# A change to a kernel

A Trainium2 kernel in raw Bass. Each change is traced through the code before it is run; then its result is given, and at the end why.

## The inputs

From the reference program:

~~~python
D_MODEL = 1024
BATCH = 1
SEQ = 512
DEPTH = 4
N_MIXERS = 3
EXPAND = 2
D_INNER = EXPAND * D_MODEL
CONF_KERNEL = 31
SHORT_KERNEL = 3
FOX_HEADS = 16
FOX_HEAD_DIM = D_INNER // FOX_HEADS
Q_BLOCK = 128
NORM_EPS = 1e-6
N_A = (DEPTH + 2) // 3
N_B = (DEPTH + 1) // 3
N_C = DEPTH // 3
DEPTH_2 = 1
HEAD_DIM = 64
N_HEADS_A = 8
N_IDX_HEADS = 8
IDX_DIM = 32
TOPK_TOKENS = 256
N_HEADS_B = 8
N_KV_GROUPS_B = 2
HEADS_PER_GROUP = N_HEADS_B // N_KV_GROUPS_B
CMP_BLOCK = 32
CMP_STRIDE = 16
CMP_HIDDEN = 128
SLC_BLOCK = 64
N_SLC_BLOCKS = 16
WINDOW = 512
FORCED_SCORE = 1.0e4
N_BUCKETS = 32
MAX_DISTANCE = 128
D_FF = 4 * D_MODEL
Q_BLOCK_A = 128
Q_BLOCK_B = 64
EPS = 1e-6
W_QA = N_HEADS_A * HEAD_DIM
W_KA = HEAD_DIM
W_VA = HEAD_DIM
W_QI = N_IDX_HEADS * IDX_DIM
W_KI = IDX_DIM
W_WI = N_IDX_HEADS
W_QB = N_HEADS_B * HEAD_DIM
W_KVB = 6 * N_KV_GROUPS_B * HEAD_DIM
W_GB = 3 * N_HEADS_B
W_GATE = 2 * D_MODEL
_drawn_inputs = setup_inputs
def setup_inputs(seed=0):
    out = dict(first_inputs(seed))
    for name, value in second_inputs(seed + 1).items():
        if name != "x":
            out[name + "_2"] = value
    return out
def setup_inputs(seed=0):
    import zlib
    import numpy as np
    out = dict(_drawn_inputs(seed))
    spreads = {}
    factors = {'a_conv_b': 3.935,
     'a_ln_b': 7.112,
     'b_q_norm': 3.692,
     'b_k_norm': 4.119,
     'norm_mix_2': 5.909,
     'cmp_pe_k_2': 8.0,
     'cmp_pe_v_2': 4.081,
     'norm_mlp_2': 3.504,
     'norm_final_2': 2.719}
    for name, (base, spread) in spreads.items():
        noise = np.random.default_rng([zlib.crc32(name.encode()), seed]).standard_normal(out[name].shape)
        drawn = base * np.exp(spread * noise) if base else spread * noise
        out[name] = __import__('jax').numpy.asarray(drawn.astype(out[name].dtype))
    for name, factor in factors.items():
        out[name] = (out[name] * factor).astype(out[name].dtype)
    return out
~~~

## The kernel

This version passes the check below. Parts that the changes do not touch are left out, as marked.

~~~python
from contextlib import ExitStack
import numpy as np
import concourse.bass as bass
from concourse import mybir
ALU = mybir.AluOpType
ACT = mybir.ActivationFunctionType
F32 = mybir.dt.float32
F32R = mybir.dt.float32r
P = 128
T = 512
NB = T // P
D = 1024
KD = D // P
E = 2048
KE = E // P
EPS = 1e-6
NEG = -1e30
TAPS = 31
PAD = TAPS - 1
UW = T + PAD
# ... lines 21 to 25 left out
        self.sem, self.n, self.at = sem, 0, {}
# ... lines 27 to 29 left out
    def then_inc(self, signal, *key, by=1):
        if self.ins is not None:
            self.ins.then_inc(signal.sem, by)
            return
        assert key not in signal.at, key
        signal.n += by
        signal.at[key] = signal.n
class Engine:
    def __init__(self, e):
        self.e, self.seen = e, {}
    def wait_ge(self, signal, *key):
        if self.e is not None and self.seen.get(signal, 0) < signal.at[key]:
            self.seen[signal] = signal.at[key]
            self.e.wait_ge(signal.sem, signal.at[key])
    def mm(self, o, l, r, first, last):
        return Op(None if self.e is None else self.e.matmul(o, l, r, start=first, stop=last, skip_group_check=True))
# ... lines 46 to 80 left out
def build_program(nc, x, a_norm, a_w_in, a_conv_w, a_conv_b, a_ln_g, a_ln_b, a_w_out, b_norm,
# ... lines 82 to 85 left out
    with ctx:
# ... lines 87 to 115 left out
        banks = [ctx.enter_context(nc.psum_tensor(f"ps{i}", [P, T], F32)) for i in range(8)]
# ... lines 117 to 157 left out
        def wide(w, c0, used):
            specs.append(("wide", w, c0, used))
        def deep(w, k0, *c0, used):
            specs.append(("deep", w, (c0, k0), used))
        a_gate, a_val, a_z = sig("a_gate"), sig("a_val"), sig("a_z")
        p_mm, p_out = sig("p_mm"), sig("p_out")
        b_f, b_z, b_v, b_p = sig("b_f"), sig("b_z"), sig("b_v"), sig("b_p")
        c_g = sig("c_g")
        s_g, s_tok, s_br = sig("s_g"), sig("s_tok"), sig("s_br")
        f_g = sig("f_g")
        FIRST_A = [0, 0]
        def layer_a_chunks(j):
            FIRST_A[j] = len(specs)
            for i in range(KE):
                cols(a_w_in[j], (i * P, P), (E + i * P, P), used=(a_val, j, i))
            for i in range(KE // 2):
                cols(a_w_in[j], (2 * E + 256 * i, 256), used=(a_z, j, 2 * i + 1))
# ... lines 175 to 177 left out
        cols(b_w_in[0], (4 * E, 16), (3 * E, 112), used=(b_f, "gemm"))
        for i in range(KE // 2):
            cols(b_w_in[0], (3 * E + 256 * i, 256), used=(b_z, 2 * i + 1))
        for h in range(16):
# ... lines 182 to 184 left out
            cols(b_w_in[0], (h * P, P), (E + h * P, P), used=(b_p, h, 1))
        pairs(b_w_out[0], 1, KE)
        FIRST_C = len(specs)
        for i in range(KE):
            cols(c_w_in[0], (2 * E + i * P, P), (i * P, P), used=(c_g, i, 1))
            cols(c_w_in[0], (E + i * P, P), (3 * E + i * P, P), used=(c_g, i, 3))
# ... lines 191 to 207 left out
        for quad in range(2):
            wide(w_branch_a[0], 512 * quad, used=(s_br, quad, 0, 3))
            wide(w_branch_b[0], 512 * quad, used=(s_br, quad, 1, 3))
        pairs(w_out[0], 4, KD)
        FIRST_F = len(specs)
        for i in range(16):
            cols(w_mlp_in[0], (256 * i, 256), used=(f_g, 2 * i + 1))
# ... lines 215 to 233 left out
        def load_chunk(sp, i):
# ... lines 235 to 239 left out
            if kind in ("in", "deep"):
# ... lines 241 to 245 left out
                for n, (c0, width) in enumerate(runs):
                    sp.dma(dst[:, :, o:o + width], src[:, :, c0:c0 + width]).then_inc(
# ... lines 248 to 250 left out
                sp.dma(slot.rearrange("p (k c) -> p k c", k=2), src[:, what:what + 2, :]).then_inc(
                    w_landed[i % 2], i, -1, by=16)
            else:
                sp.dma(slot.rearrange("p (k c) -> p k c", k=4), src[:, :, what:what + 512]).then_inc(
                    w_landed[i % 2], i, -1, by=16)
        def split_hi(act, i):
            if i < len(specs):
                for n, (r, h) in enumerate(zip(halves(WR, i), halves(WH, i))):
                    act.wait_ge(w_landed[i % 2], i, -1)
                    if i >= 2:
                        act.wait_ge(*specs[i - 2][3])
                    act.act(h, r, ACT.Copy).then_inc(w_hi, i, n)
        def split_lo(pool, i):
            if i < len(specs):
                for n, (r, h, l) in enumerate(zip(halves(WR, i), halves(WH, i), halves(WL, i))):
                    pool.wait_ge(w_hi, i, n)
                    pool.tt(l, r, h, ALU.subtract).then_inc(w_lo, i, n)
# ... lines 268 to 274 stand in the diff
                wait_h(pe, gen, k)
# ... lines 276 to 281 stand in the diff
            for n in range(2):
                pe.wait_ge(w_lo, i, n)
            for kk in range(4):
                k = 4 * part + kk
                wait_h(pe, gen, k)
                wh, wl = halves(WH, i)[kk // 2][:, kk % 2, :], halves(WL, i)[kk // 2][:, kk % 2, :]
                pe.mm(o, hs(HH, k, sl), wh, k == 0, False)
                pe.mm(o, hs(HH, k, sl), wl, False, False)
                op = pe.mm(o, hs(HL, k, sl), wh, False, k == 7)
            return op
        rs_dve, rs_act = sig("rs_dve"), sig("rs_act")
        def rsqrt_vector(dve, name, src, n, scale):
            v, s, y, a, b, c, r = (small(n, name, i) for i in range(7))
            dve.ts(v, src, scale, EPS, ALU.mult, ALU.add).then_inc(rs_dve, name, "v")
            dve.wait_ge(rs_act, name)
            dve.reciprocal(y, s).then_inc(rs_dve, name, "y")
            newton(dve, name, v, y, a, b, c, r)
# ... lines 299 to 317 left out
        def column_sums(pe, o, tile, first, last):
            for tb in range(NB):
                op = pe.mm(o[:, tb:tb + 1], tile[:, tb * P:(tb + 1) * P], ones[:, 0:1], first and tb == 0, last)
# ... lines 321 to 375 left out
        TILES = {0: KE, 1: KE, 2: KE, 3: KE, 4: KD, 5: 32}
# ... lines 377 to 422 left out
        def project_tensor(pe, p, first):
            nk, c0 = TILES[p], first
            def add(k, n):
                i, s = c0 + k // 2, k % 8
# ... lines 427 to 431 left out
            def wait_tile(k):
                pe.wait_ge(w_lo, c0 + k // 2, k % 2)
# ... lines 434 to 436 left out
                for n in range(8):
                    if k == 0:
                        wait_bank(pe, p, n)
                    op = add(k, n)
                op.then_inc(p_mm, p, k)
            wait_tile(nk - 2)
            for n in range(8):
                add(nk - 2, n)
                wait_tile(nk - 1)
                add(nk - 1, n).then_inc(p_out, p, n)
                if p in (2, 5) and n:
                    sum_square(pe, p // 2, n - 1)
            if p in (2, 5):
                sum_square(pe, p // 2, 7)
        def part_scalar(act, p, k, src, wait_h_free):
            s = k % 8
# ... lines 453 to 459 stand in the diff
            eng.tt(hs(HL, k % 8), src, hs(HH, k % 8), ALU.subtract).then_inc(p_lov if k % 2 else p_lop, p, k)
        def add_x(dve, p, n):
            dve.wait_ge(p_out, p, n)
            dve.tt(xs(n), xs(n), banks[n][:, :], ALU.add).then_inc(x_new, p, n)
        def scaled_vector(dve, p, gen, g):
            for n in range(8):
                add_x(dve, p, n)
                if 1 <= n < 6:
                    scale_vector(dve, gen, g, n - 1)
            for k in (5, 6, 7):
                scale_vector(dve, gen, g, k)
        x_in, small_in, consts = sig("x_in"), sig("small_in"), sig("consts")
        xt_made, vec_turned = sig("xt_made"), sig("vec_turned")
        vec_v, vec_a = sig("vec_v"), sig("vec_a")
        bias_mm, bias_sb, bias_out, tab_neg = sig("bias_mm"), sig("bias_sb"), sig("bias_out"), sig("tab_neg")
        XIN = ar(0, NB * D)
# ... lines 476 to 554 left out
        def setup_scalar(act):
            for k in range(KD):
                square(act, 0, k)
                if k == 3:
                    split_hi(act, 0)
        def vectors_scalar(act):
            for j in range(2):
                act.wait_ge(vec_turned, "c", j)
                act.act(CW[:, j * 496:(j + 1) * 496], banks[5 + j][:, 0:496], ACT.Copy).then_inc(vec_a, j)
        a_sig, a_u, a_zs = sig("a_sig"), sig("a_u"), sig("a_zs")
        a_diag, a_init_p, a_init_a, a_tap, a_ev = (sig(n) for n in ("a_diag", "a_init_p", "a_init_a", "a_tap", "a_ev"))
        a_prod, a_add, a_turn, a_mom = sig("a_prod"), sig("a_add"), sig("a_turn"), sig("a_mom")
        a_agg, a_mr, a_rb, a_mb = sig("a_agg"), sig("a_mr"), sig("a_rb"), sig("a_mb")
        a_ln, a_silu, a_out = sig("a_ln"), sig("a_silu"), sig("a_out")
        U = [ar(i * UW, UW) for i in range(KE)]
        AZ = [ar(KE * UW + i * T) for i in range(KE)]
        A0 = KE * (UW + T)
        SIG = [ar(A0 + i * T) for i in range(2)]
        ACC = [ar(A0 + (2 + i) * T) for i in range(2)]
        PROD = [ar(A0 + (4 + i) * T) for i in range(4)] + SQS + DGS[:1]
        RING = len(PROD)
        REST = DGS[1]
# ... lines 577 to 583 stand in the diff
        BY_PE = [(i, k) for i in PE_BEGINS for k in (PAD, PAD - 1)]
        POOLED = sorted(POOL_TAPS)
        Z_LATE = 3
        def conv_plan():
            taps = {i: list(range(POOL_TAPS.get(i, 0), LAST_TAP[i] + 1)) for i in CHAIN}
            adds = {i: list(range(PAD)) if POOL_TAPS[i] == PAD else list(range(1, POOL_TAPS[i])) + [PAD] for i in POOLED}
            plan, begun, open_, ended, done, turned, pooled = [], 0, [], {}, {}, [], []
            for slot in range(2 * KE + 1):
                rest = slot == 2 * KE
                at = {"begin": [], "tap": [], "evac": [], "start": [], "add": [], "turn": [], "moments": []}
                at["moments"] = plan[-1]["turn"] if plan else []
                ripe = sorted((i for i in done if done[i] + 1 < slot and i not in turned), key=lambda i: done[i])
                at["turn"] = ripe[:1]
                turned += at["turn"]
                for i in CHAIN:
                    if ended.get(i) == slot - 1:
                        at["evac"].append(i)
                        if i not in POOL_TAPS:
                            done[i] = slot
# ... lines 603 to 614 stand in the diff
                        i = two[n % len(two)]
                        at["tap"].append((i, taps[i].pop(0)))
# ... lines 617 to 628 stand in the diff
                        if not adds[i]:
                            done[i] = slot
                plan.append(at)
            assert begun == len(CHAIN) and not any(taps.values()) and not any(adds.values())
            late = [i for i in CHAIN if ended[i] == 2 * KE]
            return plan, late, [i for i in range(KE) if i not in turned]
        PLAN, LATE_EVAC, LATE_TURN = conv_plan()
        ADDS = [key for at in PLAN for key in at["add"]]
        RING_OF = {key: n for n, key in enumerate(key for key in ADDS if key[1] < PAD)}
        KEY_OF = {n: key for key, n in RING_OF.items()}
        TURN_BANK = {i: 3 for at in PLAN for i in at["turn"]}
        TURN_BANK.update((i, (2, 3)[n % 2]) for n, i in enumerate(LATE_TURN))
        TURNS = [i for at in PLAN for i in at["turn"]] + LATE_TURN
        def conv_w(j, k, i):
            return CW[:, j * 496 + k * 16 + i:j * 496 + k * 16 + i + 1]
        def a_vec(name, j, i):
            return vb[name][:, 16 * j + i:16 * j + i + 1]
# ... lines 646 to 649 left out
        def wait_conv(eng, j, i):
            if i in POOL_TAPS:
# ... lines 652 to 664 left out
        def turn_u(pe, j, i):
# ... lines 666 to 669 left out
                pe.wait_ge(a_mom, j, before[-1], NB - 1)
            elif TURN_BANK[i] == 2:
                pe.wait_ge(a_zs, j, KE - Z_LATE - 1)
            elif j:
                pe.wait_ge(x_new, 2, 3)
            for tb in range(NB):
                op = pe.turn(b[:, tb * P:(tb + 1) * P], U[i][:, PAD + tb * P:PAD + (tb + 1) * P], ident[:, :])
            op.then_inc(a_turn, j, i)
        def moments(dve, j, i):
            dve.wait_ge(a_turn, j, i)
            for tb in range(NB):
                o = (tb * KE + i) * 6
                dve.bn_stats(ST[:, o:o + 6], banks[TURN_BANK[i]][:, tb * P:(tb + 1) * P]).then_inc(a_mom, j, i, tb)
        def z_tensor(pe, j, n):
            if n >= 3:
                pe.wait_ge(a_zs, j, n - 3)
                if n == KE - 1 and LATE_TURN:
# ... lines 687 to 693 stand in the diff
            if j == 0:
                biases_tensor(pe)
            for slot in range(2 * KE + 1):
                if slot < KE:
                    if slot >= 2:
                        pe.wait_ge(a_u, j, slot - 2)
                    gemm(pe, c0 + slot, 1, banks[2 * slot % 3][:, :], gen).then_inc(a_gate, j, slot)
                    if slot:
                        pe.wait_ge(a_sig, j, slot - 1)
                    gemm(pe, c0 + slot, 0, banks[(2 * slot + 1) % 3][:, :], gen).then_inc(a_val, j, slot)
                elif slot < 2 * KE - Z_LATE:
                    z_tensor(pe, j, slot - KE)
                for i in PLAN[slot]["begin"]:
                    if i in PE_BEGINS:
                        pe.wait_ge(a_u, j, i)
                        wait_chain_bank(pe, j, i)
                        for k in (PAD, PAD - 1):
                            pe.wait_ge(a_diag, j, i, k)
                            pe.mm(chain_bank(i)[:, :], DIAG[BY_PE.index((i, k)) % 5], U[i][:, k:k + T], k == PAD,
                                  k < PAD).then_inc(a_init_p, j, i, k)
                for i in PLAN[slot]["turn"]:
                    turn_u(pe, j, i)
# ... lines 716 to 727 stand in the diff
            r = mean_square_vector(dve, j)
            dve.wait_ge(rs_dve, ("ms", j), "r")
            diagonal(dve, ("norm", j), 0, r)
            if j == 0:
                vectors_vector(dve)
            normalise_vector(dve, j)
            if j == 0:
                biases_vector(dve)
            dve.wait_ge(consts, "a_pads", j)
            for slot in range(2 * KE + 1):
                if slot < KE:
                    dve.wait_ge(a_sig, j, slot)
                    dve.wait_ge(a_val, j, slot)
                    dve.tt(U[slot][:, PAD:], banks[(2 * slot + 1) % 3][:, :], SIG[slot % 2], ALU.mult).then_inc(
                        a_u, j, slot)
                for i in PLAN[slot]["moments"]:
                    moments(dve, j, i)
                for i, k in PLAN[slot]["tap"]:
                    b = chain_bank(i)[:, :]
                    if k > POOL_TAPS.get(i, 0):
                        dve.wait_ge(a_tap, j, i, k - 1)
                    else:
                        if i in PE_BEGINS:
                            dve.wait_ge(a_init_p, j, i, PAD - 1)
# ... lines 752 to 771 left out
            def centre(i):
                u = U[i][:, PAD:]
# ... lines 774 to 776 left out
            for i in range(KE + 2):
                if i < KE:
                    u = U[i][:, PAD:]
# ... lines 780 to 783 left out
                if 1 <= i <= KE:
                    u = U[i - 1][:, PAD:]
                    dve.wait_ge(a_silu, j, i - 1)
                    dve.wait_ge(a_zs, j, i - 1)
                    dve.tt(u, u, AZ[i - 1], ALU.mult).then_inc(a_out, j, i - 1)
                if 1 <= i < KE:
                    centre(i)
                if i % 2 and i >= 3:
                    part_low(dve, 3 * j, i - 2, U[i - 2][:, PAD:])
            scaled_vector(dve, 3 * j, 3 * j + 1, va["norm_mix" if j else "b_norm"])
        def diagonals_scalar(act, j, i):
            for k in (PAD, PAD - 1):
                n = BY_PE.index((i, k))
                if n >= 5:
                    act.wait_ge(a_init_p, j, *BY_PE[n - 5])
                act.act(DIAG[n % 5], ident[:, :], ACT.Copy, scale=conv_w(j, k, i)).then_inc(a_diag, j, i, k)
        def evacuate_scalar(act, j, i):
            act.wait_ge(a_tap, j, i, LAST_TAP[i])
            o = REST if i in POOL_TAPS else U[i][:, PAD:]
            act.act(o, chain_bank(i)[:, :], ACT.Identity, bias=a_vec("conv_b", j, i)).then_inc(a_ev, j, i)
        def conv_scalar(act, j, at):
            for i in at["begin"]:
                n = CHAIN.index(i)
                if i not in PE_BEGINS:
                    act.wait_ge(a_u, j, i)
                    wait_chain_bank(act, j, i)
                    act.act(chain_bank(i)[:, :], U[i][:, PAD:], ACT.Copy, scale=conv_w(j, PAD, i)).then_inc(a_init_a, j, i)
                if n + 1 < len(CHAIN) and CHAIN[n + 1] in PE_BEGINS:
                    diagonals_scalar(act, j, CHAIN[n + 1])
            for i in at["evac"]:
                evacuate_scalar(act, j, i)
            for i in at["start"]:
                act.wait_ge(a_u, j, i)
                act.wait_ge(consts, "a_pads", j)
                if POOLED.index(i) >= 2:
                    wait_conv(act, j, POOLED[POOLED.index(i) - 2])
                if POOL_TAPS[i] == PAD:
                    act.act(acc_of(i), U[i][:, PAD:], ACT.Identity, scale=conv_w(j, PAD, i),
                            bias=a_vec("conv_b", j, i)).then_inc(a_prod, j, i, "start")
                else:
                    act.act(acc_of(i), U[i][:, 0:T], ACT.Copy, scale=conv_w(j, 0, i)).then_inc(a_prod, j, i, "start")
            for i, k in at["add"]:
                if k < PAD:
                    n = RING_OF[i, k]
                    if n >= RING:
                        act.wait_ge(a_add, j, *KEY_OF[n - RING])
                    elif n >= 4:
                        act.wait_ge(hl_v, 3 * j, 6)
                        act.wait_ge(hl_p, 3 * j, 7)
                        act.wait_ge(dg_spread, ("norm", j))
                    act.act(PROD[n % RING], U[i][:, k:k + T], ACT.Copy, scale=conv_w(j, k, i)).then_inc(a_prod, j, i, k)
        def layer_a_scalar(act, j):
            gen, c0, p = 3 * j, FIRST_A[j], 3 * j
# ... lines 837 to 840 left out
            def silu_z(n):
                act.wait_ge(a_z, j, n)
                if j == 0:
                    act.wait_ge(bias_out)
                act.act(AZ[n], banks[(2 + n) % 3][:, :], ACT.Silu).then_inc(a_zs, j, n)
            for slot in range(2 * KE + 1):
                if slot < KE:
                    split_hi(act, c0 + slot + 1)
                    act.wait_ge(a_gate, j, slot)
                    if slot >= 2:
                        act.wait_ge(a_u, j, slot - 2)
                    act.act(SIG[slot % 2], banks[2 * slot % 3][:, :], ACT.Sigmoid).then_inc(a_sig, j, slot)
                elif slot < 2 * KE - Z_LATE:
                    if slot % 2 == 0:
                        split_hi(act, c0 + KE + (slot - KE) // 2 + 1)
                    silu_z(slot - KE)
                conv_scalar(act, j, PLAN[slot])
# ... lines 858 to 878 stand in the diff
            split_hi(act, c0 + KE + KE)
            for k in range(KD):
                scale_scalar(act, 3 * j + 1, va["norm_mix" if j else "b_norm"], SQUARES[3 * j + 1], k)
        def conv_gpsimd(pool, j, at):
            for i, k in at["add"]:
                mine = [m for n, m in ADDS if n == i]
                at_ = mine.index(k)
                if at_:
                    pool.wait_ge(a_add, j, i, mine[at_ - 1])
                else:
                    pool.wait_ge(a_prod, j, i, "start")
                acc, o = acc_of(i), U[i][:, PAD:] if k == mine[-1] else acc_of(i)
                if k < PAD:
                    pool.wait_ge(a_prod, j, i, k)
                    pool.tt(o, acc, PROD[RING_OF[i, k] % RING], ALU.add).then_inc(a_add, j, i, k)
                else:
                    pool.wait_ge(a_ev, j, i)
                    pool.tt(o, acc, REST, ALU.add).then_inc(a_add, j, i, k)
        def layer_a_gpsimd(pool, j):
            c0 = FIRST_A[j]
# ... lines 899 to 906 left out
            pool.memset(AR[:, 0:KE * UW].rearrange("p (i u) -> p i u", i=KE)[:, :, 0:PAD], 0.0).then_inc(consts, "a_pads", j)
            for slot in range(2 * KE + 1):
                if slot < KE:
                    split_lo(pool, c0 + slot + 1)
                elif slot < 2 * KE - 2 and slot % 2 == 0:
                    split_lo(pool, c0 + KE + (slot - KE) // 2 + 1)
                conv_gpsimd(pool, j, PLAN[slot])
            split_lo(pool, c0 + KE + KE // 2)
            for i in range(0, KE, 2):
                part_low(pool, 3 * j, i, U[i][:, PAD:])
                if i == 0:
                    split_lo(pool, c0 + KE + KE // 2 + 1)
                if i >= 4:
                    split_lo(pool, c0 + KE + KE // 2 + i // 2)
            split_lo(pool, c0 + KE + KE)
# ... lines 922 to 965 left out
        BZ = [ar(i * T) for i in range(KE)]
# ... lines 967 to 993 left out
        def head_part_tensor(pe, h, half):
# ... lines 995 to 998 left out
            gemm(pe, HEAD_CHUNK[h], half, banks[half][:, :], 1).then_inc(b_p, h, half)
# ... lines 1000 to 1068 left out
        def layer_b_tensor(pe):
            pe.wait_ge(x_new, 0, 4)
            gemm(pe, FIRST_B, 0, banks[4][:, :], 1).then_inc(b_f, "gemm")
# ... lines 1072 to 1078 left out
            for n in range(KE):
# ... lines 1080 to 1083 left out
                gemm(pe, FIRST_B + 1 + n // 2, n % 2, banks[n % 4][:, :], 1).then_inc(b_z, n)
# ... lines 1085 to 1176 left out
        def layer_b_vector(dve):
            dve.wait_ge(b_f, "gemm")
# ... lines 1179 to 1191 left out
            for n in range(KE):
                dve.wait_ge(b_z, n)
                dve.wait_ge(rb_made, 1)
                dve.tt(BZ[n], banks[n % 4][:, :], RB, ALU.mult).then_inc(b_zq, n)
            values_vector(dve, 0)
            for h in range(18):
# ... lines 1198 to 1211 left out
                if h >= 2:
                    dve.wait_ge(b_w, h - 2, 3)
                    dve.wait_ge(b_zs, h - 2)
                    dve.tt(BZ[h - 2], banks[3][:, :], BZ[h - 2], ALU.mult).then_inc(b_o, h - 2)
# ... lines 1216 to 1227 left out
            for k in range(1, KE, 2):
                dve.wait_ge(b_o, k)
                part_low(dve, 1, k, BZ[k])
            scaled_vector(dve, 1, 2, va["c_norm"])
        def values_scalar(act, g):
            split_hi(act, V_CHUNK[g] + 1)
            split_hi(act, V_CHUNK[g] + 2)
# ... lines 1235 to 1247 left out
        def layer_b_scalar(act):
            split_hi(act, FIRST_B + 1)
# ... lines 1250 to 1256 left out
            for n in range(KE):
                if n % 2 == 0:
                    split_hi(act, FIRST_B + 2 + n // 2)
# ... lines 1260 to 1264 left out
                act.act(BZ[n], BZ[n], ACT.Silu).then_inc(b_zs, n)
# ... lines 1266 to 1269 left out
            for h in range(18):
                if h < 16:
                    split_hi(act, HEAD_CHUNK[h] + 1)
                    act.wait_ge(b_p, h, 0)
# ... lines 1274 to 1278 left out
                if h < 16:
                    act.wait_ge(b_p, h, 1)
# ... lines 1281 to 1284 left out
                    copy_turned_scalar(act, h - 2, 2)
                if 1 <= h <= 16:
                    for i in range(NB):
                        act.wait_ge(b_ttr, h - 1, i)
                        act.act(BP[i], BP[i], ACT.Exp, scale=-1.0, bias=small(1, "b_max", h - 1, i),
                                accum_out=small(4, "b_sum", h - 1)[:, i:i + 1]).then_inc(b_exp, h - 1, i)
                if h in (3, 7, 11):
                    values_scalar(act, (h + 1) // 4)
                if h < 16:
                    for half in range(2):
                        act.wait_ge(b_var, h, half)
                        if h:
                            act.wait_ge(b_nrm, h - 1, half, 3)
                        elif half == 0:
                            act.wait_ge(b_zq, KE - 1)
                        act.act(BY2[half], VAR[half], ACT.Ln).then_inc(b_y, h, half, 0)
                        act.wait_ge(b_y, h, half, 0)
# ... lines 1302 to 1308 stand in the diff
                scale_scalar(act, 2, va["c_norm"], SQUARES[2], k)
        def layer_b_gpsimd(pool):
            pool.wait_ge(p_out, 0, 7)
            pool.dma(FB, bass.AP(b_f_bias.tensor, 0, [[0, P], [1, 16]])).then_inc(b_fb, by=16)
            pool.memset(TRI, 1.0).then_inc(consts, "tri0")
            pool.wait_ge(consts, "tri0")
            pool.select(TRI[:, 0:P], ALU.is_ge, 0.0, [[1, P]], -1).then_inc(consts, "tri")
            split_lo(pool, FIRST_B + 1)
            pool.copy(onesr, ones[:, :]).then_inc(consts, "onesr")
            for i in range(KE // 2):
                split_lo(pool, FIRST_B + 2 + i)
                if i == 1:
                    pool.wait_ge(b_negc)
                    pool.dma(negc_rows, NEGC[0:16, :]).then_inc(b_negc_out, by=16)
            split_lo(pool, V_CHUNK[0] + 1)
            split_lo(pool, V_CHUNK[0] + 2)
            for h in range(16):
# ... lines 1326 to 1340 left out
            for k in range(0, KE, 2):
                pool.wait_ge(b_o, k)
                part_low(pool, 1, k, BZ[k])
# ... lines 1344 to 1348 left out
        CY = [ar(i * T) for i in range(KE)]
# ... lines 1350 to 1352 left out
        def layer_c_tensor(pe):
            for i in range(KE):
                for n in range(4):
# ... lines 1356 to 1363 left out
                    gemm(pe, FIRST_C + 2 * i + n // 2, n % 2, banks[4 * (i % 2) + n][:, :], 2).then_inc(c_g, i, n)
# ... lines 1365 to 1370 left out
            project_tensor(pe, 2, FIRST_A[1] - 8)
        def layer_c_vector(dve):
# ... lines 1373 to 1375 left out
            for i in range(KE):
                s, b, y = i % 2, banks[4 * (i % 2):4 * (i % 2) + 4], CY[i]
                dve.wait_ge(c_g, i, 0)
                dve.wait_ge(rb2_made, 2)
                dve.tt(CS[s], b[0][:, :], RB2, ALU.mult).then_inc(c_v, i, 0)
                dve.wait_ge(c_g, i, 1)
# ... lines 1382 to 1386 left out
                dve.wait_ge(c_g, i, 3)
# ... lines 1388 to 1395 left out
                dve.wait_ge(c_g, i, 2)
# ... lines 1397 to 1401 left out
                dve.tt(y, y, CZ[s], ALU.mult).then_inc(c_v, i, 7)
            for k in range(1, KE, 2):
                part_low(dve, 2, k, CY[k])
            for n in range(KD):
                add_x(dve, 2, n)
        def layer_c_scalar(act):
            for i in range(KE):
                for n in range(2):
                    split_hi(act, FIRST_C + 2 * i + n + 1)
                    if i == 0:
                        if n == 0:
                            rms_scalar(act, 2)
                        else:
                            rb_scalar(act, 2, banks[6], True)
                act.wait_ge(c_v, i, 1)
                act.act(CY[i], CU[i % 2][:, 2:], ACT.Copy, scale=va["c_conv"][:, 32 + i:33 + i]).then_inc(c_y, i)
                act.wait_ge(c_v, i, 2)
# ... lines 1419 to 1425 stand in the diff
                square(act, 1, k)
        def layer_c_gpsimd(pool):
            pool.wait_ge(p_out, 1, 7)
            for s in range(2):
                pool.memset(CU[s][:, 0:2], 0.0).then_inc(consts, "c_pads", s)
            for c in range(2 * KE):
                split_lo(pool, FIRST_C + c + 1)
            for k in range(0, KE, 2):
                pool.wait_ge(c_v, k, 7)
                part_low(pool, 2, k, CY[k])
                split_lo(pool, FIRST_A[1] - 7 + k // 2)
        s_row, s_tokv, s_gate, s_fix = sig("s_row"), sig("s_tokv"), sig("s_gate"), sig("s_fix")
        s_i, s_relu, s_acc, s_top, s_mask = (sig(n) for n in ("s_i", "s_relu", "s_acc", "s_top", "s_mask"))
        s_w1 = [sig("s_w1k"), sig("s_w1v")]
        s_w2, s_tab = sig("s_w2"), [sig("s_tab_b"), sig("s_tab_a0"), sig("s_tab_a1")]
        s_pe, s_pek, s_c, s_cst, s_gelu, s_ck = (sig(n) for n in ("s_pe", "s_pek", "s_c", "s_cst", "s_gelu", "s_ck"))
        s_cs, s_cp, s_cexp, s_ct, s_cev = (sig(n) for n in ("s_cs", "s_cp", "s_cexp", "s_ct", "s_cev"))
# ... lines 1443 to 1450 left out
        BIAS = take(8 * T)
# ... lines 1452 to 1472 left out
        MIX = [BIAS[:, n * T:(n + 1) * T] for n in range(8)]
# ... lines 1474 to 1477 left out
        class Unit:
            def __init__(self, n):
# ... lines 1480 to 1488 left out
                self.first, self.last = self.branch != 1, self.branch != 0
# ... lines 1490 to 1572 left out
        def compress_rest_tensor(pe, n):
# ... lines 1574 to 1577 left out
            op.then_inc(s_c, n, "rest")
# ... lines 1579 to 1581 left out
        def compress_rest_vector(dve, n):
            dve.wait_ge(s_c, n, "rest")
# ... lines 1584 to 1606 left out
        def compressed_vector(dve, i):
            ncmp, pc = 8 * i + 7, compressed_probs(i)
            c0 = 128 * i + 96
            bias = t3(BIAS, 8)[:, :, c0 - 16 * (ncmp - 1):c0 + 1:16][:, :, ::-1]
# ... lines 1611 to 1647 left out
        def turned_scalar(act, i):
            act.wait_ge(s_ct, i)
            act.wait_ge(s_c, 1, "rest")
# ... lines 1651 to 1733 left out
        def second_tensor(pe):
            gen = 4
            for half in range(2):
                pe.wait_ge(x_new, 3, half)
                gemm(pe, CS0, half, banks[half][:, :], gen).then_inc(s_g, "qi", half)
            pe.wait_ge(x_new, 3, 4)
            rms_tensor(pe, 4, banks[4], SQUARES[4])
            for half in range(2):
                pe.wait_ge(x_new, 3, 2 + half)
                gemm(pe, CS0 + 1, half, banks[2 + half][:, :], gen).then_inc(s_g, "ka", half)
# ... lines 1744 to 1753 left out
            gemm(pe, C_KV, 0, banks[2][:, :], gen).then_inc(s_g, "kv", 0)
            pe.wait_ge(s_row, "ki")
            gemm(pe, C_KV, 1, banks[3][:, :], gen).then_inc(s_g, "kv", 1)
            index_tensor(pe, 1, range(4))
            pe.wait_ge(s_row, "kv", 0, 3)
            gemm(pe, C_KK, 0, banks[2][:, :], gen).then_inc(s_g, "kk", 0)
# ... lines 1760 to 1762 left out
            gemm(pe, C_KK, 1, banks[3][:, :], gen).then_inc(s_g, "kk", 1)
# ... lines 1764 to 1766 left out
            gemm(pe, C_QB, 0, banks[0][:, :], gen).then_inc(s_g, "qb", 0)
# ... lines 1768 to 1770 left out
            gemm(pe, C_QB, 1, banks[1][:, :], gen).then_inc(s_g, "qb", 1)
# ... lines 1772 to 1774 left out
            gemm(pe, C_QB + 1, 0, banks[0][:, :], gen).then_inc(s_g, "qb", 2)
# ... lines 1776 to 1785 left out
            gemm(pe, C_QB + 1, 1, banks[1][:, :], gen).then_inc(s_g, "qb", 3)
            for j in range(2):
                for half in range(2):
                    pe.wait_ge(s_row, "qa" if j else "qb", half if j else 2 + half)
                    gemm(pe, C_QA + j, half, banks[half][:, :], gen).then_inc(s_g, "qa", 2 * j + half)
# ... lines 1791 to 1820 left out
            for n in range(16):
# ... lines 1822 to 1828 left out
                if n < 15:
                    gemm(pe, i, half, o, gen).then_inc(s_g, "gate", n)
# ... lines 1831 to 1837 left out
            for quad in range(2):
                for br in range(2):
                    i = C_BR + 2 * quad + br
                    for n in range(4):
# ... lines 1842 to 1858 left out
                        op.then_inc(s_br, quad, br, n)
# ... lines 1860 to 1883 left out
        def second_vector(dve):
# ... lines 1885 to 1931 left out
            for n in range(26):
# ... lines 1933 to 1942 left out
                if n >= 2 and UNITS[n - 2].last:
# ... lines 1944 to 1955 left out
            for quad in range(2):
                for br in range(2):
                    for n in range(4):
                        gt = GT[8 * br + 4 * quad + n]
                        dve.wait_ge(s_br, quad, br, n)
                        dve.wait_ge(s_gs, 8 * br + 4 * quad + n)
                        dve.tt(gt, banks[4 * br + n][:, :], gt, ALU.mult).then_inc(s_br_v, quad, br, n)
            for k in range(1, KD, 2):
                dve.wait_ge(s_mix, k)
                part_low(dve, 4, k, MIX[k])
            scaled_vector(dve, 4, 5, va["norm_mlp"])
        def second_scalar(act):
            split_hi(act, CS0 + 1)
            rms_scalar(act, 4)
            split_hi(act, CS0 + 2)
            rb_scalar(act, 4, banks[5], False)
            split_hi(act, CS0 + 3)
            split_hi(act, CS0 + 4)
# ... lines 1974 to 1976 left out
            split_hi(act, C_KV + 1)
            index_scalar(act, 1, range(4))
            split_hi(act, C_KK + 1)
# ... lines 1980 to 1982 left out
            split_hi(act, C_QB + 1)
# ... lines 1984 to 1987 left out
            split_hi(act, C_QB + 2)
            index_scalar(act, 3, range(4, 8))
            for j in range(2):
                split_hi(act, C_QA + j + 1)
# ... lines 1992 to 2010 left out
                if w:
                    unit_turn_scalar(act, w, 3)
                if u:
                    unit_scores_scalar(act, u, 1)
                    unit_scores_scalar(act, u, 0)
            for n in range(16):
                if n % 2 == 0:
                    split_hi(act, C_GATE + n // 2 + 1)
                if n == 15:
                    for s in range(8):
                        act.wait_ge(s_g, *(("step", s) if s < 7 else ("gate", 15)))
                        act.wait_ge(u_o, 16 + 2 * s + 1 if s < 4 else 4 * (s - 4) + 3)
                        act.act(hs(HH, s), (QA + QB)[s], ACT.Copy).then_inc(s_ohi, s)
                act.wait_ge(s_gq, n)
                act.act(GT[n], GT[n], ACT.Sigmoid).then_inc(s_gs, n)
            for n in range(4):
# ... lines 2027 to 2033 stand in the diff
                scale_scalar(act, 5, va["norm_mlp"], SQUARES[5], k)
        def table_gpsimd(pool, n, h0, first, count):
            src = bass.AP(scratch.tensor, (h0 + first) * NDIST, [[1, P], [NDIST, count], [1, T]])
            pool.wait_ge(bias_out)
            pool.dma(t3(BIAS, 8)[:, first:first + count, :], src).then_inc(s_tab[n], by=16)
        def second_gpsimd(pool):
            pool.wait_ge(p_out, 3, 7)
            for n in (6, 7):
                pool.wait_ge(x_new, 3, n)
            split_lo(pool, CS0 + 1)
            split_lo(pool, CS0 + 2)
            for n, (w, pe_) in enumerate(((w1_k, pe_k), (w1_v, pe_v))):
                pool.dma(t3(W1[n], 16), w[0].rearrange("(l p) n -> p l n", p=P)).then_inc(s_w1[n], 0, by=16)
                pool.dma(PES[n][0:16, :], pe_[0].rearrange("(l e) d -> l (e d)", e=2)).then_inc(s_w1[n], 1, by=16)
            pool.dma(W2K[:, 0:64], w2_k[0]).then_inc(s_w2, 0, by=16)
            pool.dma(W2K[:, 64:128], w2_k[0]).then_inc(s_w2, 1, by=16)
# ... lines 2050 to 2059 left out
            pool.wait_ge(s_c, 1, "rest")
# ... lines 2061 to 2075 left out
            for n in range(4):
                split_lo(pool, C_BR + n + 1)
                if n % 2:
                    for m in range(4):
# ... lines 2080 to 2082 left out
                        pool.tt(MIX[k], GT[k], GT[8 + k], ALU.add).then_inc(s_mix, k)
            for k in range(0, KD, 2):
                part_low(pool, 4, k, MIX[k])
# ... lines 2086 to 2089 left out
        FH = [ar(i * T) for i in range(32)]
        FR = [ar((32 + i) * T) for i in range(2)]
        def feed_forward_tensor(pe):
            for n in range(32):
# ... lines 2094 to 2097 left out
                gemm(pe, FIRST_F + n // 2, n % 2, banks[n % 6][:, :], 5).then_inc(f_g, n)
# ... lines 2099 to 2105 left out
        def feed_forward_vector(dve):
            rms_vector(dve, 5, banks[6], 1)
            for n in range(32):
                dve.wait_ge(f_relu, n)
                dve.wait_ge(rb2_made, 5)
                dve.tt(FH[n], FR[n % 2], RB2, ALU.mult).then_inc(f_v, n, 0)
                dve.wait_ge(f_v, n, 0)
                dve.tt(FH[n], FH[n], FR[n % 2], ALU.mult).then_inc(f_v, n, 1)
            for k in range(1, 32, 2):
                part_low(dve, 5, k, FH[k])
            for n in range(KD):
                add_x(dve, 5, n)
        def feed_forward_scalar(act):
            for n in range(32):
                if n % 2 == 0:
                    split_hi(act, FIRST_F + n // 2 + 1)
                if n == 0:
                    rms_scalar(act, 5)
                if n in (0, 1):
                    continue
                if n == 2:
                    rb_scalar(act, 5, banks[7], True)
                for m in (0, 1, 2) if n == 2 else (n,):
                    act.wait_ge(f_g, m)
                    if m >= 2:
                        act.wait_ge(f_v, m - 2, 1)
# ... lines 2132 to 2138 stand in the diff
                square(act, 2, k)
        def feed_forward_gpsimd(pool):
            for n in range(16):
                split_lo(pool, FIRST_F + n + 1)
            for k in range(0, 32, 2):
                part_low(pool, 5, k, FH[k])
                split_lo(pool, FIRST_F + 17 + k // 2)
        e_xg, e_t, e_v, e_a, stored = sig("e_xg"), sig("e_t"), sig("e_v"), sig("e_a"), sig("stored")
        XG = [ar(k * T) for k in range(KD)]
        YOUT = [ar(KD * T + tb * D, D) for tb in range(NB)]
        def finish_tensor(pe):
            for tb in range(NB):
                for q in range(2):
                    if tb >= 2:
                        pe.wait_ge(e_a if q else e_v, tb - 2)
                    elif tb or q:
                        pe.wait_ge(x_new, 5, 2 * tb + q)
# ... lines 2156 to 2271 left out
~~~

## The check

Each version is built for the chip and then run in the instruction-level simulator with its race detector on. The run must end, and the outputs must be finite and agree with the reference within bounds. A version can fail by a data race, a semaphore race, a deadlock, NaN or inf, wrong values, a read of memory that it has not written, or a refusal by the build. The simulator fills memory that was never written with NaN and refuses most reads of bytes that still belong to an earlier tile.

## Change 1, to the kernel above

~~~diff
--- before.py
+++ after.py
@@ -268,7 +268,7 @@
         hh, hl_v, hl_p = sig("hh"), sig("hl_v"), sig("hl_p")
         def wait_h(pe, gen, k):
             pe.wait_ge(hl_p if gen in (0, 3) and k % 2 else hl_v, gen, k)
-        def gemm(pe, i, half, o, gen):
+        def gemm(pe, i, half, o, gen, last=None):
             pe.wait_ge(w_lo, i, half)
             wh, wl = halves(WH, i)[half], halves(WL, i)[half]
             for k in range(8):
@@ -276,6 +276,8 @@
                 pe.mm(o, wh[:, k, :], hs(HH, k), k == 0, False)
                 pe.mm(o, wh[:, k, :], hs(HL, k), False, False)
                 op = pe.mm(o, wl[:, k, :], hs(HH, k), False, k == 7)
+                if last and k < 7:
+                    op.then_inc(*last, k)
             return op
         def gemm_tokens(pe, i, part, tb, o, gen):
             sl = slice(tb * P, (tb + 1) * P)
@@ -453,7 +455,7 @@
             if k >= 8:
                 act.wait_ge(p_mm, p, k - 8)
             else:
-                wait_h_free(act)
+                wait_h_free(act, k)
             act.act(hs(HH, s), src, ACT.Copy).then_inc(p_hi, p, k)
         def part_low(eng, p, k, src):
             eng.wait_ge(p_hi, p, k)
@@ -577,7 +579,7 @@
         DIAG = [ar(A0 + 8 * T + i * P, P) for i in range(5)]
         MV, MRS = ST[:, 384:392], ST[:, 392:396]
         BY = MV.rearrange("p (b s) -> p s b", s=2)
-        POOL_TAPS = {1: PAD, 3: PAD, 8: PAD, 9: 14}
+        POOL_TAPS = {2: PAD, 4: PAD, 9: PAD, 10: 14}
         CHAIN = [i for i in range(KE) if POOL_TAPS.get(i, 0) < PAD]
         PE_BEGINS = CHAIN[3:]
         LAST_TAP = {i: PAD - 2 if i in PE_BEGINS else PAD - 1 for i in CHAIN}
@@ -603,12 +605,12 @@
                 def begin():
                     i = CHAIN[begun]
                     free = begun < 4 or ended.get(CHAIN[begun - 4], slot) < slot
-                    return i if free and i + (i in PE_BEGINS) <= slot else None
+                    return i if free and i + (i >= 2) <= slot else None
                 while begun < len(CHAIN) and begin() is not None:
                     at["begin"].append(CHAIN[begun])
                     open_.append(CHAIN[begun])
                     begun += 1
-                room = PAD * KE if rest else 15 if slot < KE else 8
+                room = PAD * KE if rest else 15 + (slot >= 3) if slot < KE else 8
                 for n in range(room):
                     two = [i for i in open_ if taps[i]][:2]
                     if two:
@@ -617,12 +619,12 @@
                         if not taps[i]:
                             ended[i] = slot
                 for i in POOLED:
-                    if i <= slot and i not in pooled and len([m for m in pooled if adds[m]]) < 2:
+                    if i < slot and i not in pooled and len([m for m in pooled if adds[m]]) < 2:
                         pooled.append(i)
                         at["start"].append(i)
-                room = PAD * KE if rest else 4 + slot % 2 if slot < KE else 2 + slot % 2
+                room = PAD * KE if rest else 5 + slot % 2 if slot < KE else 2 + slot % 2
                 for n in range(room):
-                    two = [i for i in pooled if i < slot and adds[i] and (adds[i][0] < PAD or ended.get(i, slot) < slot)]
+                    two = [i for i in pooled if adds[i] and (adds[i][0] < PAD or ended.get(i, slot) < slot)]
                     if two:
                         i = two[n % len(two)]
                         at["add"].append((i, adds[i].pop(0)))
@@ -687,7 +689,8 @@
                     pe.wait_ge(a_mom, j, LATE_TURN[(len(LATE_TURN) - 1) // 2 * 2], NB - 1)
             else:
                 pe.wait_ge(a_sig if n == 1 else a_u, j, KE - 1 if n else KE - 2)
-            gemm(pe, FIRST_A[j] + KE + n // 2, n % 2, banks[(2 + n) % 3][:, :], 3 * j).then_inc(a_z, j, n)
+            gemm(pe, FIRST_A[j] + KE + n // 2, n % 2, banks[(2 + n) % 3][:, :], 3 * j,
+                 (a_z, j, "last") if n == KE - 1 else None).then_inc(a_z, j, n)
         def layer_a_tensor(pe, j):
             gen, c0 = 3 * j, FIRST_A[j]
             normalise_tensor(pe, j)
@@ -716,12 +719,12 @@
             for i in LATE_TURN:
                 turn_u(pe, j, i)
             z_tensor(pe, j, KE - 3)
-            z_tensor(pe, j, KE - 2)
             wait_chain_bank(pe, j, CHAIN[-1])
             for i in CHAIN[-4:]:
                 pe.wait_ge(a_ev, j, i)
             spread(pe, ("ln", j), 1, banks[4][:, :])
             spread(pe, ("lnm", j), 0, banks[5][:, :])
+            z_tensor(pe, j, KE - 2)
             z_tensor(pe, j, KE - 1)
             project_tensor(pe, 3 * j, c0 + KE + KE // 2)
         def layer_a_vector(dve, j):
@@ -858,21 +861,22 @@
             for i in LATE_EVAC:
                 evacuate_scalar(act, j, i)
             rsqrt_scalar(act, ("ln", j), NB)
-            split_hi(act, c0 + KE + KE // 2)
-            silu_z(KE - 3)
             act.wait_ge(dg_spread, ("ln", j))
             act.act(SIG[0], banks[4][:, :], ACT.Copy).then_inc(a_rb, j)
             act.wait_ge(dg_spread, ("lnm", j))
             act.act(SIG[1], banks[5][:, :], ACT.Copy).then_inc(a_mb, j)
+            silu_z(KE - 3)
             for i in range(KE):
                 u = U[i][:, PAD:]
                 act.wait_ge(a_ln, j, i, 1)
                 act.act(u, u, ACT.Silu, scale=a_vec("ln_g", j, i), bias=a_vec("ln_b", j, i)).then_inc(a_silu, j, i)
+                if i == 0:
+                    split_hi(act, c0 + KE + KE // 2)
                 act.wait_ge(a_out, j, i)
-                part_scalar(act, p, i, u, lambda e: e.wait_ge(a_z, j, KE - 1))
-                if i < 2:
-                    silu_z(KE - 2 + i)
-                if i == 1:
+                part_scalar(act, p, i, u, lambda e, k: e.wait_ge(a_z, j, *(("last", k) if k < 7 else (KE - 1,))))
+                if i in (1, 3):
+                    silu_z(KE - 2 + i // 2)
+                if i == 2:
                     split_hi(act, c0 + KE + KE // 2 + 1)
                 if i >= 5 and i % 2:
                     split_hi(act, c0 + KE + KE // 2 + i // 2)
@@ -1302,7 +1306,7 @@
                         act.act(BY2[half], BY2[half], ACT.Exp, scale=-0.5).then_inc(b_y, h, half, 1)
             for k in range(KE):
                 act.wait_ge(b_o, k)
-                part_scalar(act, 1, k, BZ[k], lambda e: e.wait_ge(b_p, 15, 1))
+                part_scalar(act, 1, k, BZ[k], lambda e, k: e.wait_ge(b_p, 15, 1))
                 if k % 2 == 0:
                     split_hi(act, FIRST_C - 7 + k // 2)
             for k in range(KD):
@@ -1419,7 +1423,7 @@
                 act.act(CZ[i % 2], CZ[i % 2], ACT.Silu).then_inc(c_z, i)
             for k in range(KE):
                 act.wait_ge(c_v, k, 7)
-                part_scalar(act, 2, k, CY[k], lambda e: e.wait_ge(c_g, KE - 1, 3))
+                part_scalar(act, 2, k, CY[k], lambda e, k: e.wait_ge(c_g, KE - 1, 3))
                 if k % 2 == 0:
                     split_hi(act, FIRST_A[1] - 7 + k // 2)
             for k in range(KD):
@@ -2027,7 +2031,7 @@
                 split_hi(act, C_BR + n + 1)
             for k in range(KD):
                 act.wait_ge(s_mix, k)
-                part_scalar(act, 4, k, MIX[k], lambda e: e.wait_ge(s_br, 1, 1, 3))
+                part_scalar(act, 4, k, MIX[k], lambda e, k: e.wait_ge(s_br, 1, 1, 3))
                 if k % 2 == 0:
                     split_hi(act, FIRST_F - 3 + k // 2)
             for k in range(KD):
@@ -2132,7 +2136,7 @@
                     act.act(FR[m % 2], banks[m % 6][:, :], ACT.Relu).then_inc(f_relu, m)
             for k in range(32):
                 act.wait_ge(f_v, k, 1)
-                part_scalar(act, 5, k, FH[k], lambda e: e.wait_ge(f_g, 31))
+                part_scalar(act, 5, k, FH[k], lambda e, k: e.wait_ge(f_g, 31))
                 if k % 2 == 0:
                     split_hi(act, FIRST_F + 17 + k // 2)
             for k in range(KD):
~~~

### Trace

1. The hunks, in order.
 - `gemm` gains `last`: extra increments after k = 0..6.
 - `wait_h_free(act, k)` and all five lambdas take k.
 - `POOL_TAPS` becomes {2, 4, 9: PAD, 10: 14}, so `CHAIN`, `PE_BEGINS`, `LAST_TAP` and `BY_PE` shift.
 - `begin()` uses `i + (i >= 2) <= slot`; tap room is 15, then 16 from slot 3, then 8 from slot 16; pooled starts need `i < slot`; adds may share the start's slot; add room rises by one in GEMM slots.
 - `z_tensor` passes `(a_z, j, "last")` for n = 15.
 - `z_tensor(KE - 2)` moves behind the spreads of banks 4 and 5.
 - On ACT, `silu_z(13)` follows the SIG copies, `silu_z(14)` and `silu_z(15)` go to i = 1 and 3, and two `split_hi` calls move.

2. `op.then_inc(*last, k)` expands to `then_inc(a_z, j, "last", k)`. The keys (j, "last", 0..6) are fresh, so the assert on repeated keys holds. The counts run z14, last 0..6, then (j, 15), all on PE. MATMULs finish in program order (the Trainium skill, TensorE), so each count has one meaning. The increment sits on `wl × HH[k]`, the third and final reader of part k in the last GEMM, and the weight splits do not alias it. HL[k] is rewritten only after `p_hi`. Overwriting part k then is ordered; k = 7 waits for (j, 15).

3. Do all callers of the lambda agree? `wait_h_free(act, k)` is called with two arguments, and the lambdas for p = 1, 2, 4, 5 and layer A all take `e, k`. No arity fault.

4. The z tail. z13 writes bank 15 % 3 = 0, z14 bank 1, z15 bank 2. z14 waits for `a_zs` 11, z15 for `a_zs` 12 and a late moment; ACT has done `silu_z` up to 12 by slot 28. ACT waits for `dg_spread` before `silu_z(13)`; PE reaches the spreads after z13, which needs only `a_zs` 10. `split_hi(c0 + 24)` waits for (a_z, j, 13), already issued. `silu_z(14)` at i = 1 waits for z14, which waits on nothing later in ACT. This tail shows no cycle.

5. The new plan has to be run. CHAIN = [0, 1, 3, 5, 6, 7, 8, 10, 11, 12, 13, 14, 15], called c0..c12. PE_BEGINS is c3..c12. Tap counts: c0..c2 have 30, PE chains 29, c7 (tile 10) has range(14, 29) = 15. Earliest slots by `i + (i >= 2)`: c0 0, c1 1, c2 4, c3 6, c4 7, c5 8, c6 9, c7 11, c8 12, c9 13, c10 14, c11 15, c12 16.

6. Slots 0 to 8, alternating over the first two open chains by n % 2.
 - Slot 0: c0 leaves 15. Slot 1: c0 7, c1 23. Slot 2: c0 ends, c1 15. Slot 3: c1 ends.
 - Slot 4: c2 leaves 14. Slot 5: c2 ends. Slot 6: c3 leaves 13.
 - Slot 7: c3 5, c4 21. Slot 8: c3 ends at n = 8; c4 14, c5 25.

7. Slots 9 to 15.
 - Slot 9: c4 6, c5 17. Slot 10: c4 ends at n = 10; c5 10, c6 26.
 - Slot 11: c7 begins; c5 2, c6 18.
 - Slot 12: c8 begins; c5 ends at n = 2; c7 takes n = 3, 5, ..., 15 and leaves 8; c6 leaves 11.
 - Slot 13: c9 begins (c5 ended at 12); c6 leaves 3, c7 takes 8 and ends.
 - Slot 14: c10 is ready but `ended.get(c6, 14) < 14` is false, so nothing begins; c6 ends at n = 4.
 - Slot 15: c10 (tile 13) begins, since c6 ended at 14. c11 (tile 14) also begins: 14 + 1 <= 15 and c7 ended at 13. c12 needs slot 16.
 So PLAN[15]["begin"] = [13, 14], and PLAN[15]["evac"] = [8], c6 having ended in slot 14.

8. What does ACT do in slot 15? `conv_scalar` runs `for i in at["begin"]` wholly before `for i in at["evac"]`.
 - For 13, the next chain is 14: `diagonals_scalar(act, j, 14)`. Tile 14 is PE index 8, entries 16 and 17, waiting on BY_PE[11] and BY_PE[12], that is (11, 29) and (12, 30). Tiles 11 and 12 began in slots 12 and 13, so these can be met.
 - For 14, the next is 15: entries 18 and 19. Entry 18 waits for BY_PE[13] = (12, 29). Entry 19 waits for BY_PE[14], which is PE index 7, first entry: (13, 30). That is `act.wait_ge(a_init_p, j, 13, PAD)`.

9. Who increments (13, PAD)? PE in slot 15: `pe.wait_ge(a_u, j, i)`, then `wait_chain_bank(pe, j, i)`, then the matmuls into `chain_bank(13)`. The body of `wait_chain_bank` is left out. `begin()` frees the bank of chain n through `ended.get(CHAIN[begun - 4])`, so c10 reuses c6's bank, with four chain banks. That bank's last reader is `evacuate_scalar(act, j, 8)`, which increments `a_ev`. A wait that keeps c10 from overwriting tile 8's sum must be on `a_ev` of tile 8 or on something that implies it; anything weaker would be a race in the same place.

10. Is tile 8's evacuation issued earlier? It is in PLAN[15]["evac"], behind the begin loop where ACT stands at the wait for (13, PAD). The chain: ACT waits for PE's init of 13; PE waits for `a_ev` of 8; ACT issues that evacuation only after the wait it is stuck in. Could `seen` skip the wait? The earlier `a_init_p` waits reach only BY_PE[13], a smaller count, so it is emitted. ACT's instructions stand in one in-order queue; nothing passes the wait.

11. Would the old plan have met this? With old CHAIN [0, 2, 4, 5, 6, 7, 9, 10, ...] and 15 taps, c5 and c6 both end in slot 12, so c9 begins in 13 and c10 in 14, one per slot, with c6's evacuation in 13. In slot 15, c11 still needs c7, which has 18 taps left after slot 13 and cannot end before 15. No pair formed there; the new pairing stems from c6 and c7 ending in the other order.

12. The pooled side, briefly. Adds in the start's slot are ordered: ACT issues the start before the adds, and the Pool waits for `a_prod` "start". Ring reuse waits for `a_add`. Tile 10's final add waits for `a_ev`, evacuated in slot 14. No further fault needs following.

13. Weighing: the `last` increments and the z order close; the conv schedule does not. In slot 15 of layer A with j = 0, ACT and PE wait on each other on every schedule, provided `wait_chain_bank` guards the bank by the evacuation, as its use requires. The forecast is a deadlock, met before any output is compared.

Verdict before the run: it deadlocks (chance of passing: 6 in 100).

### Result

The version deadlocked.

~~~text
DeadlockException: Deadlock detected!
simulate(): machine quiescent with 27 timeline(s) still parked — deadlock:
  core 0 I-128: parked on SemWait { wait: SyncWait { sync_type: semaphore, id: 117, ant_name: Some("w_lo"), wait_mode: sem_ge_imm, wait_value: Some(36), wait_reg: None }, receive_overhead_ns: 0 }
  core 0 I-14261: parked on SemWait { wait: SyncWait { sync_type: semaphore, id: 162, ant_name: Some("a_turn"), wait_mode: sem_ge_imm, wait_value: Some(7), wait_reg: None }, receive_overhead_ns: 7 }
  core 0 I-1571: parked on SemWait { wait: SyncWait { sync_type: semaphore, id: 159, ant_name: Some("a_ev"), wait_mode: sem_ge_imm, wait_value: Some(8), wait_reg: None }, receive_overhead_ns: 12 }
[cut]
~~~

## Trying a fix

Steps 8 to 10 found it: I-1571 waits for `a_ev` at 8. Evacuations run 0, 1, 3, 5, 6, 7, 10, 8, so 8 is tile 8's, held behind ACT's begin loop. The repair must issue evacuations before begins, which keeps the new plan.

~~~diff
--- before.py
+++ after.py
@@ -806,4 +806,6 @@
             act.act(o, chain_bank(i)[:, :], ACT.Identity, bias=a_vec("conv_b", j, i)).then_inc(a_ev, j, i)
         def conv_scalar(act, j, at):
+            for i in at["evac"]:
+                evacuate_scalar(act, j, i)
             for i in at["begin"]:
                 n = CHAIN.index(i)
@@ -814,6 +816,4 @@
                 if n + 1 < len(CHAIN) and CHAIN[n + 1] in PE_BEGINS:
                     diagonals_scalar(act, j, CHAIN[n + 1])
-            for i in at["evac"]:
-                evacuate_scalar(act, j, i)
             for i in at["start"]:
                 act.wait_ge(a_u, j, i)
~~~

An evacuation waits only for a last tap from the slot before, which no begin of its own slot feeds. PE then starts 13, and entry 19 of the diagonals can follow. Tile 10 still reaches `REST` before its add. No space or plan entry changes. The later begin, 15 in slot 20, needs no further diagonal. What remains is a second fault in the moved z tail or the left-out bank waits. Chance of passing: 86 in 100.

The patched version passed the check.

The pass confirms that evacuating before beginning breaks the cycle, and that the moved z tail and the left-out waits hold no second fault that this check sees; no chip run was made. The patch cures the fault and keeps the whole change. It gives up an overlap: begins and diagonals now queue behind the slot's evacuations and their tap waits. Moving only the `diagonals_scalar` calls behind the evacuations would also do by the code, untested, so the try's "must issue evacuations before begins" was too strong.

## Why change 1 failed

A wait must not precede, on its own in-order queue, the instruction that satisfies it, directly or through another engine. The rule comes from the code. A chip would hang too (not run), since the Trainium skill makes the ScalarE queue strict FIFO. The old plan, with the same loop order, began at most one tile per slot, so the diagonal's wait always reached a tile begun in an earlier slot.

The trace in hindsight. The forecast was right. Steps 8 to 10 decided it, on the plan of steps 5 to 7, and they hold. The old plan's 18 taps left on c7 after slot 13 in step 11 hold as well. Step 9 rested on the left-out body of `wait_chain_bank`; the message's wait on `a_ev`, and the pass of the patched version, support that it waits for the evacuation. The printed part of the message shows no wait on `a_init_p`, so ACT's side rests on the code. No second fault was named, and the patched version showed none.

To carry over. When a change to a static schedule alters what a slot issues, as where one slot comes to begin two chains, run the plan to that slot and check whether a wait there depends, through another engine, on an instruction queued behind it on the same engine.
